# A change to a kernel

A Trainium2 kernel in raw Bass. Each change is traced through the code before it is run; then its result is given, and at the end why.

## The inputs

From the reference program:

~~~python
D_MODEL = 2048
BATCH = 1
SEQ = 128
DEPTH = 1
DEC_BATCH = 1
DEC_SEQ = 512
PAST_LEN = 256
GRID_W = 64
N_HEADS = 16
N_KV_HEADS = 4
HEAD_DIM = 128
Q_GROUP = N_HEADS // N_KV_HEADS
ATTN_WIDTH = N_HEADS * HEAD_DIM
KV_WIDTH = N_KV_HEADS * HEAD_DIM
WINDOW = 128
BLOCK = 128
CONV_WIDTH = D_MODEL // 2
CONV_KERNEL = 31
N_EXPERTS = 16
D_EXPERT = D_MODEL // 2
EC_FACTOR = 2
ROPE_BASE = 10000.0
EPS = 1e-6
N_MOD = 6
NEG = -1e30
SPLITS = (2 * CONV_WIDTH,
          2 * CONV_WIDTH + ATTN_WIDTH,
          2 * CONV_WIDTH + ATTN_WIDTH + KV_WIDTH,
          2 * CONV_WIDTH + ATTN_WIDTH + 2 * KV_WIDTH,
          2 * CONV_WIDTH + ATTN_WIDTH + 2 * KV_WIDTH + D_MODEL)
IN_COLS = 2 * CONV_WIDTH + ATTN_WIDTH + 2 * KV_WIDTH + 2 * D_MODEL
kernel_name = "hybrid_diffusion_conformer_swa_ec_step"
_drawn_inputs = setup_inputs
def setup_inputs(seed: int = 0) -> dict:
    key = jax.random.key(seed)
    ks = jax.random.split(key, 32)
    f32 = jnp.float32
    nrm = lambda k, shp, s: jax.random.normal(k, shp, f32) * s
    D = D_MODEL
    return {
        "x_prompt": nrm(ks[0], (BATCH, SEQ, D), 1.0),
        "x_sample": nrm(ks[1], (DEC_BATCH, DEC_SEQ, D), 1.0),
        "c": nrm(ks[2], (DEC_BATCH, D), 1.0),
        "cache_k": nrm(ks[3], (DEC_BATCH, DEPTH, PAST_LEN, N_KV_HEADS, HEAD_DIM), 1.0),
        "cache_v": nrm(ks[4], (DEC_BATCH, DEPTH, PAST_LEN, N_KV_HEADS, HEAD_DIM), 1.0),
        "c_ctx": nrm(ks[5], (D,), 1.0),
        "w_ada": nrm(ks[6], (DEPTH, D, N_MOD * D), 0.5 * D ** -0.5),
        "b_ada": nrm(ks[7], (DEPTH, N_MOD * D), 0.01),
        "norm1_g": 1.0 + nrm(ks[8], (DEPTH, D), 0.01),
        "w_in": nrm(ks[9], (DEPTH, D, IN_COLS), D ** -0.5),
        "conv_dw": nrm(ks[10], (DEPTH, CONV_KERNEL, CONV_WIDTH), CONV_KERNEL ** -0.5),
        "conv_dw_b": nrm(ks[11], (DEPTH, CONV_WIDTH), 0.01),
        "conv_ln_g": 1.0 + nrm(ks[12], (DEPTH, CONV_WIDTH), 0.01),
        "conv_ln_b": nrm(ks[13], (DEPTH, CONV_WIDTH), 0.01),
        "w_conv_out": nrm(ks[14], (DEPTH, CONV_WIDTH, D), CONV_WIDTH ** -0.5),
        "attn_sink": nrm(ks[15], (DEPTH, N_HEADS), 0.5),
        "w_attn_out": nrm(ks[16], (DEPTH, ATTN_WIDTH, D), ATTN_WIDTH ** -0.5),
        "w_out": nrm(ks[17], (DEPTH, D, D), D ** -0.5),
        "norm2_g": 1.0 + nrm(ks[18], (DEPTH, D), 0.01),
        "w_router": nrm(ks[19], (DEPTH, D, N_EXPERTS), D ** -0.5),
        "b_router": nrm(ks[20], (DEPTH, N_EXPERTS), 0.01),
        "w_exp_gate": nrm(ks[21], (DEPTH, N_EXPERTS, D, D_EXPERT), D ** -0.5),
        "w_exp_up": nrm(ks[22], (DEPTH, N_EXPERTS, D, D_EXPERT), D ** -0.5),
        "w_exp_down": nrm(ks[23], (DEPTH, N_EXPERTS, D_EXPERT, D), D_EXPERT ** -0.5),
        "final_norm_g": 1.0 + nrm(ks[24], (D,), 0.01),
    }
def setup_inputs(seed=0):
    import zlib
    import numpy as np
    out = dict(_drawn_inputs(seed))
    spreads = {}
    factors = {'cache_k': 6.151,
     'cache_v': 5.115,
     'b_ada': 4.327,
     'norm1_g': 5.971,
     'conv_dw_b': 8.0,
     'conv_ln_g': 8.0,
     'conv_ln_b': 8.0,
     'attn_sink': 8.0,
     'norm2_g': 8.0,
     'b_router': 8.0,
     'final_norm_g': 5.661}
    for name, (base, spread) in spreads.items():
        noise = np.random.default_rng([zlib.crc32(name.encode()), seed]).standard_normal(out[name].shape)
        drawn = base * np.exp(spread * noise) if base else spread * noise
        out[name] = __import__('jax').numpy.asarray(drawn.astype(out[name].dtype))
    for name, factor in factors.items():
        out[name] = (out[name] * factor).astype(out[name].dtype)
    return out
~~~

## The kernel

This version passes the check below. Parts that the changes do not touch are left out, as marked.

~~~python
import concourse.bass as bass
from concourse import mybir
from concourse.alu_op_type import AluOpType as ALU
F32 = mybir.dt.float32
F32R = mybir.dt.float32r
U32 = mybir.dt.uint32
ACT = mybir.ActivationFunctionType
AX = mybir.AxisListType.X
ds = bass.ds
D = 2048
KT = D // 128
NL = 512
# ... lines 13 to 15 left out
NH, NKV, HD = 16, 4, 128
# ... lines 17 to 33 left out
A1, QN, GN, SN, TN, CN, ON = 2 * KT, 24, 16, 32, 16, 8, 16
ADA = 6 * KT
U = 4
US = 8
G_Q = A1 - 2
LAG = 4
G_S = A1 + 2
# ... lines 41 to 47 left out
G_T = G_S + 3 * SN
# ... lines 49 to 56 left out
ERING = 12
LEAD = ERING - 2
# ... lines 59 to 68 left out
def build(nc, a, out):
# ... lines 70 to 86 left out
    hhi, o = at("hhi", [128, KT, N], F32R, X0)
    hlo, o = at("hlo", [128, KT, N], F32R, o)
# ... lines 89 to 126 left out
    att8, _ = at("att8", [128, 8, N], F32, o)
# ... lines 128 to 135 left out
    pt_sb, o = at("pt_sb", [128, 640], F32, o)
# ... lines 137 to 232 left out
    ps = nc.alloc_psum_tensor("ps", [128, 2, 512], F32)
    pt = nc.alloc_psum_tensor("pt", [128, 2, 512], F32)
# ... lines 235 to 238 left out
    at_d = dr("att", [NH, 128, N])
# ... lines 240 to 272 left out
    att_tr, att_pt, att_pv, att_out = sem("att_tr"), sem("att_pt"), sem("att_pv"), sem("att_out")
    att_v = sem("att_v")
    att_stored = [sem("att_stored0"), sem("att_stored1")]
    conv_done = sem("conv_done")
    th_ready, th_stored = sem("th_ready"), [sem("th_stored0"), sem("th_stored1")]
    attn_loaded, attn_hi, attn_lo = (*q_loaded, kv_loaded, values_loaded), sem("attn_hi"), sem("attn_lo")
# ... lines 279 to 283 left out
    mix_sum, mix_hi, mix_lo = sem("mix_sum"), sem("mix_hi"), sem("mix_lo")
# ... lines 285 to 316 left out
    STEPS = att_steps()
    NS = len(STEPS)
# ... lines 319 to 342 left out
    def sync_program(sp):
        def load(src, slot, use, first=False):
            if not first:
                sp.wait_ge(raw_freed[slot], 2 * use)
            sp.dma_start(raw[:, slot, :], src).then_inc(raw_loaded[slot], 16)
# ... lines 348 to 376 left out
        for i in range(SN // US):
            for k in range(US):
                slot, use = raw_use(G_S, 3, US, i, k)
                load(a["w_in"][i * US + (QN + GN + k)], slot, use)
                for b in range(2):
                    at_ = G_S + 3 * k + 1 + b
# ... lines 383 to 385 left out
        for name, first, n in (("w_attn_out", G_T, TN), ("w_conv_out", G_C, CN), ("w_out", G_O, ON)):
# ... lines 387 to 419 left out
    def pool_program(pool):
# ... lines 421 to 439 left out
        def rotate(n, dst, state=None, stored=0):
            pool.wait_ge(rope_b, n + 1)
            if state is None or stored:
# ... lines 443 to 450 left out
            if state is not None:
                pool.dma_start(state, rbs[:, NL:N]).then_inc(rope_stored, 16)
        for n in range(NKV):
            store_v(n)
        for n, src in enumerate((hhi, hlo)):
            pool.dma_start(b12_d[n], src[:, 0:KH, HALF:N]).then_inc(kept, 16)
        for n in range(NKV):
            rotate(n, kT_d[n], out["k"][n], 32 * n)
        with pool.Fori(0, NH) as n:
            rotate(n + NKV, qT_d[n], None, 16 * n + 32 * NKV)
        def load_keys(i):
            load_q(i, 0)
            pool.wait_ge(att_qk, NS * i + 10)
# ... lines 464 to 466 left out
        def load_values(i):
            pool.wait_ge(att_pv, NS * i + 1)
            settle()
            pool.dma_start(vg[:, 0:5, :], v_d[i]).then_inc(values_loaded, 16)
            pool.dma_start(vg[:, 5:7, :], a["cache_v"][i]).then_inc(values_loaded, 16)
        def load_q(i, h):
# ... lines 473 to 478 stand in the diff
                    h, j = STEPS[n]
                    if j == 0 and 0 < h and h + 1 < GROUP:
                        load_q(i, h + 1)
                    pool.wait_ge(att_out, i * NS + (n + 1) + 1)
                    settle()
                    pool.dma_start(at_d[i * GROUP + h][:, 128 * j:128 * j + 128],
                                   ao[:, n % 2, :]).then_inc(att_stored[n % 2], 16)
                    if n == NS - 2 and following is not None:
                        load_keys(following)
# ... lines 488 to 493 stand in the diff
        pool.wait_ge(rope_stored, 16 * (2 * NKV + NH))
        pool.wait_ge(v_stored, 16 * NKV)
        for m in range(CT):
            if m == CT - 1:
# ... lines 498 to 504 left out
                for n, dst in enumerate((hhi, hlo)):
# ... lines 506 to 510 left out
        for b in range(2):
            pool.wait_ge(zrow_stored[b], 16 * (CT // 2))
        for z0, t0, t1_ in ((PAD, 0, NL), (PAD + NL + 2 * PAD, NL, N)):
            pool.dma_start(zt[:, :, z0:z0 + t1_ - t0], zr_d[:, :, t0:t1_].rearrange("m p n -> p m n")).then_inc(zt_loaded, 16)
# ... lines 515 to 529 stand in the diff
        for m in range(2):
            gate_load(m, 1)
        for m in range(KT):
            pool.wait_ge(mo_ready, m + 1)
# ... lines 534 to 554 left out
        pool.wait_ge(mix_lo, KT)
# ... lines 556 to 600 left out
        pool.wait_ge(vx_stored, 16 * NKV)
        pool.wait_ge(rope_stored, 16 * (2 * NKV + NH))
# ... lines 603 to 608 left out
    def tensor_program(pe):
        def ada_unit(slot, use, u, bank, read=None):
            pe.wait_ge(raw_loaded[slot], 16 * (use + 1))
            if read is not None:
                pe.wait_ge(mod_ready, read)
            for kt in range(KT):
                g = 32 * (kt % 4)
                last = nc.tensor.matmul(bank[g:g + 32, 0:128], condw[:, kt, 30 - 2 * u:62 - 2 * u],
                                        raw[:, slot, kt * 128:kt * 128 + 128], start=u == 0 and kt < 4,
                                        stop=kt >= KT - 4, skip_group_check=True)
            last.then_inc(raw_freed[slot], 2)
# ... lines 620 to 623 left out
        def dense(d, p, dk, pk, hi, lo, k0, k1, off, kts):
            for kt in range(k0, k1):
                w = off + kt * 128
                for c in range(2):
                    o = pu[:, 2 * pk + c, 0:HALF]
                    cols = slice(c * HALF, c * HALF + HALF)
                    nc.tensor.matmul(o, whi[:, dk, w:w + 128], hi[:, kt, cols], start=kt == 0, stop=False)
                    nc.tensor.matmul(o, whi[:, dk, w:w + 128], lo[:, kt, cols], start=False, stop=False)
                    last = nc.tensor.matmul(o, wlo[:, dk, w:w + 128], hi[:, kt, cols], start=False,
                                            stop=kt == kts - 1)
            if k1 == kts:
                last.then_inc(dense_mm, 1)
# ... lines 636 to 667 left out
        for j in range(A1):
            kt, u = j // 2, j % 2
            ada_unit(*ada_use(j), u, pt[:, kt % 2, :], kt - 1 if kt > 1 and u == 0 else None)
            if kt and u == 0:
                row_out(pt[:, (kt - 1) % 2, :], rows[(kt - 1) % 2][:, :], kt, 2)
            if j == 0:
                pe.wait_ge(norm_t, 3)
                mean_over_channels(t2, ps, HALF, norm_mm)
            if j >= 5 and j % 2:
                first_units((j - 5) // 2)
        row_out(pt[:, (KT - 1) % 2, :], rows[(KT - 1) % 2][:, :], KT, 2)
# ... lines 679 to 682 left out
        def v_turn(n):
# ... lines 684 to 686 left out
            for t in range(5):
                last = nc.tensor.transpose(pt[:, t // 4, 128 * (t % 4):128 * (t % 4) + 128],
                                           vst[:, 128 * t:128 * t + 128], ident[:, :])
            last.then_inc(v_tr, 1)
        for d in range(1, NKV):
            if d >= 2:
                dense_start(d, d)
                dense(d, d, d % 2, d % 2, hhi, hlo, 0, KT, 0, KT)
# ... lines 695 to 705 left out
        for u in range(PLAIN):
            for n, b in enumerate((0, 2, 1, 3)):
                g, p = 4 * u + n, b // 2
                if n < 2:
                    if u == 0:
                        pe.wait_ge(v_read, NKV - 1 + p)
# ... lines 712 to 718 left out
                if g == 0:
                    v_turn(NKV - 1)
                    pe.sem_inc(dense_mm, SKIP)
        for v in range(FAST):
# ... lines 723 to 730 left out
            elif v - 2 < NH // 2:
                pe.wait_ge(rope_b, NKV + 2 * (v - 2) + 1)
# ... lines 733 to 752 left out
        def scores(h, j, bank, k0, k1):
            dst, rows = ps[:, bank, 0:k1 - k0], slice(128 * j, 128 * j + 128)
# ... lines 755 to 757 left out
        def qk(i, n):
            h, j = STEPS[n]
            pe.wait_ge(h_hi, keys_split(i) + n + 1)
            pe.wait_ge(h_lo, keys_split(i) + n + 1)
            pe.wait_ge(att_exp, i * NS + n + 1)
            if j < NL // 128:
                lo, hi = keys_of(j)
                scores(h, j, 0, 128 * lo, 128 * hi)
            else:
                scores(h, j, 0, NL, N).then_inc(att_qk, 1)
# ... lines 768 to 774 stand in the diff
            lo, hi = keys_of(j)
            blocks = hi - lo + 2 if j < 4 else 1
            pe.wait_ge(att_pn, i * NS + (n + 1))
            pe.wait_ge(att_out, i * NS + n + 1)
            for b in range(blocks):
# ... lines 780 to 785 stand in the diff
            vs = [*range(lo, hi), 5, 6] if j < 4 else [4]
            if n == 0:
                pe.wait_ge(values_loaded, i * 32 + 32)
            pe.wait_ge(att_pt, i * NS + (n + 1) + 1)
            for b, v in enumerate(vs):
                last = nc.tensor.matmul(pt[:, 0, 0:128], vg[:, v, :], pt_sb[:, 128 * b:128 * b + 128],
                                        start=b == 0, stop=b == len(vs) - 1)
            last.then_inc(att_pv, 1)
        def opening(c, k0, k1):
            for at_ in range(k0, k1):
# ... lines 796 to 799 left out
                nc.tensor.matmul(o, whi[:, 0, w], hhi[:, kt, cols], start=at_ == 0, stop=False)
                nc.tensor.matmul(o, whi[:, 0, w], hlo[:, kt, cols], start=False, stop=False)
                last = nc.tensor.matmul(o, wlo[:, 0, w], hhi[:, kt, cols], start=False, stop=at_ == KT - 1)
            if c and k1 == KT:
                last.then_inc(dense_mm, 1)
        for i in range(SN // US):
            for k in range(US):
                d = i * US + (QN + GN + k)
                dense_start(d, QN + GN + k, i, US)
                steps = list(range(CUT[k], CUT[k + 1]))
                parts = max(2, len(steps))
                def part(k0, k1):
                    if i == 0 and k == 0:
                        opening(1, k0, k1)
                    else:
                        dense(d, d, k % 2, k % 2, hhi, hlo, k0, k1, 0, KT)
                if i == 0 and k == 0:
# ... lines 817 to 819 left out
                    qk_past(i, 0)
                    opening(0, KH, KT)
                for x in range(parts):
                    k0, k1 = KT * x // parts, KT * (x + 1) // parts
                    after = k1 if x < 2 else k1 - 1
                    ending = k == US - 1
                    if not ending:
# ... lines 827 to 835 stand in the diff
                                 i + KT if k == 0 and x == 0 else None)
                        if ending and x == 1:
                            part(0, KT // 2)
                            if i + 1 < SN // US:
                                qk(i + 1, 0)
                                qk_past(i + 1, 0)
                            part(KT // 2, KT)
                            row_out(pt[:, 1, :], row1[:, :], i + (KT + 1), 2 * US)
# ... lines 844 to 852 stand in the diff
            dense_start(d, d)
            for kt in range(KT):
                if t == 0:
                    pe.wait_ge(attn_hi, kt + 1)
                    pe.wait_ge(attn_lo, kt + 1)
                dense(d, d, t % 2, t % 2, hhi, hlo, kt, kt + 1, 0, KT)
            if t == 1:
                pe.wait_ge(ln_sum, 1)
                mean_over_channels(ls1, ps, CO // 2, ln_mm)
            if t == 3:
                pe.wait_ge(ln_sum, 2)
                mean_over_channels(ls1, pt, CO // 2, ln_mm)
        pe.wait_ge(stage_made, 1)
        pe.wait_ge(ln_c, LN_R)
        nc.tensor.transpose(ps[0:96, 0, 0:128], stage[:, :, :, :].rearrange("p r s k -> p (r s k)"),
                            ident[:, :]).then_inc(rows_turned, 1)
        pe.wait_ge(ln_hi, CT)
        pe.wait_ge(ln_lo, CT)
        for c in range(CN):
            for b in range(2):
# ... lines 873 to 880 stand in the diff
                pe.wait_ge(x_turned, t)
                pe.wait_ge(z_turned, t)
            for q in range(5):
                last = nc.tensor.transpose(ps[:, q // 4, 128 * (q % 4):128 * (q % 4) + 128],
                                           xres[:, t % 3, 128 * q:128 * q + 128], ident[:, :])
            last.then_inc(post_tr, 1)
            if t == 0:
                pe.wait_ge(cst_sum, 1)
                nc.tensor.matmul(pt[:, 0, 0:2 * NE], ones[:, :], csum[:, :, :].rearrange("p s e -> p (s e)"),
                                 start=True, stop=True).then_inc(cst_mm, 1)
                pe.wait_ge(wrg_made, 1)
            for q in range(5):
                g, c = 32 * (q % 4), 128 * (q // 4)
                last = nc.tensor.matmul(pt[g:g + NE, 1, c:c + 128], wrg[:, q // 4, t, :],
                                        xres[:, t % 3, 128 * q:128 * q + 128], start=t == 0 and q < 4, stop=t == ON - 1,
                                        skip_group_check=True)
            last.then_inc(post_mm, 1)
# ... lines 898 to 905 stand in the diff
        for q in range(5):
            last = nc.tensor.matmul(pt[:, 0, 192 + q:193 + q], ssum[:, 128 * q:128 * q + 128], ones[:, 0:1],
                                    start=q == 0, stop=True, skip_group_check=True)
        last.then_inc(sq_mm, 1)
        pe.wait_ge(lgt_made, 2)
        nc.tensor.matmul(pu[:, 0, 0:128], lgt[:, 0:128], ident[:, :], start=True, stop=True, skip_group_check=True)
        last = nc.tensor.matmul(pu[:, 0, 128:160], lgt[:, 128:256], ident[:, 0:32], start=False, stop=True,
                                skip_group_check=True)
# ... lines 914 to 917 left out
        for q in range(5):
            last = nc.tensor.transpose(ps[0:16, q // 4, 128 * (q % 4):128 * (q % 4) + 128], lg5[:, q, :], ident[:, :])
        last.then_inc(rt_pe, 1)
        pe.wait_ge(rt_vec, RV_TOP)
        nc.tensor.transpose(pt[0:SLOTS, 0, 0:NE], vals[:, :], ident[0:16, 0:16])
        nc.tensor.transpose(pt[0:SLOTS, 0, NE:2 * NE], idxf[:, :], ident[0:16, 0:16]).then_inc(rt_pe, 1)
        def slots_turn(g, made, turn, bank):
            pe.wait_ge(xe_made, made)
            pe.wait_ge(psu_lo, turn + 1)
            for k in range(4):
                c = 128 * (4 * g + k)
                last = nc.tensor.transpose(ps[:, bank, SLOTS * k:SLOTS * k + SLOTS], xe[:, c:c + 128],
                                           ident[0:SLOTS, 0:SLOTS])
            last.then_inc(psu_mm, 1)
        def hid_turn(made, turn, bank):
            pe.wait_ge(hid_done, made)
            pe.wait_ge(psu_lo, turn + 1)
            for k in range(4):
                last = nc.tensor.transpose(ps[:, bank, SLOTS * k:SLOTS * k + SLOTS], hid[:, 128 * k:128 * k + 128],
                                           ident[0:SLOTS, 0:SLOTS])
            last.then_inc(psu_mm, 1)
        def expert(e, following):
            for j in range(EU):
# ... lines 941 to 949 left out
                for b in range(2):
                    k = 2 * (j % 8 if h < 2 else j % 4) + b
                    hi, lo = (xhi[:, k, :], xlo[:, k, :]) if h < 2 else (hthi[:, k, :], htlo[:, k, :])
                    for left, ring in ((hi, ehi), (hi, elo), (lo, ehi)):
                        for c in range(2):
                            w = 1024 * b + 512 * c
                            last = nc.tensor.matmul(pu[0:SLOTS, 2 * (h % 2) + c, :], left, ring[:, j % AHEAD, w:w + 512],
                                                    start=k == 0 and left is hi and ring is ehi,
                                                    stop=k == kts - 1 and left is lo)
# ... lines 959 to 963 left out
                if following and 18 <= j < 22:
# ... lines 965 to 979 left out
    def scalar_program(act):
        def split_hi(slot, use, d, dk):
            act.wait_ge(raw_loaded[slot], 16 * (use + 1))
            act.wait_ge(dense_mm, d_done(d))
            nc.scalar.copy(whi[:, dk, :], raw[:, slot, :]).then_inc(hi_ready, 1)
            act.wait_ge(hi_ready, d + 1)
            act.sem_inc(raw_freed[slot], 1)
        def ada_read_out(slot, use, bank, row):
            act.wait_ge(raw_freed[slot], 2 * use + 2)
            nc.scalar.copy(row, bank[:, 0:128]).then_inc(ada_read, 1)
        for freed in (att_exp, att_pt, att_out):
# ... lines 991 to 999 left out
        def first_hi(d):
            act.wait_ge(first_loaded[d], 16)
            nc.scalar.copy(whi[:, d, :], wfirst[:, d, :]).then_inc(hi_ready, 1)
# ... lines 1003 to 1007 left out
        def modulated_hi(kt):
            act.wait_ge(xn_ready, kt + 1)
            nc.scalar.copy(hhi[:, kt, :], xin[:, kt, :]).then_inc(h_hi, 1)
# ... lines 1011 to 1017 left out
        def ahead(i, k, body, first, stride, d0, count, nxt):
            if isinstance(i, int) and i * body + k + 2 >= count:
                if nxt is None:
                    return None
                m = i * body + k + 2 - count
                return (*raw_use(nxt, 1, U, 0, m), d0 + count + m)
            return (*raw_use(first, stride, body, i, k + 2), i * body + (d0 + k + 2))
        scalar_program.ahead = ahead
# ... lines 1026 to 1034 left out
        def v_tokens(n):
# ... lines 1036 to 1038 left out
            nc.scalar.copy(vtk[:, 0:640], pt[:, :, :].rearrange("p b n -> p (b n)")[:, 0:640]).then_inc(v_tok, 1)
        def block_hi(g, b, pair):
# ... lines 1041 to 1043 left out
            nc.scalar.copy(bhi[:, g % 3, :], blk[b]).then_inc(sp_hi, 1)
        def plain_hi(g):
            block_hi(g, (0, 2, 1, 3)[g % 4], g // 4)
        def sum_hi(v, n):
# ... lines 1048 to 1050 left out
            nc.scalar.copy(bhi[:, g % 3, :], src).then_inc(sp_hi, 1)
        FORMS = ("T1", "T3", "T2", "T4")
        def form_hi(form, k):
            act.wait_ge(t_made, KH * FORMS.index(form) + k + 1)
            nc.scalar.copy(half(form, True)[:, k, :], made(form, k)).then_inc(t_hi, 1)
# ... lines 1056 to 1060 left out
        def first_sum(v):
# ... lines 1062 to 1064 left out
            else:
                act.wait_ge(v_stored, 16 * NKV)
                act.wait_ge(vx_stored, 16 * NKV)
            nc.scalar.copy(e1[:, :], banks(v)[0]).then_inc(e1_made, 1)
        def sigmoid(m):
            v = NH // 2 + m
            act.wait_ge(rope_out, NKV + NH + 1)
            act.wait_ge(rope_stored, 16 * (2 * NKV + NH))
# ... lines 1073 to 1077 left out
        split_hi(*raw_use(G_Q, 1, U, 0, 2), 2, 0)
        v_out(0)
        split_hi(*raw_use(G_Q, 1, U, 0, 3), 3, 1)
# ... lines 1081 to 1132 left out
        split_hi(*raw_use(G_S, 3, US, 0, 0), QN + GN, 0)
        sigmoid(CT - 1)
        def keys_hi(i):
# ... lines 1136 to 1138 left out
            nc.scalar.copy(khi[:, :], ktg[:, :]).then_inc(h_hi, 1)
        def query_hi(i, n):
            h, j = STEPS[n]
            if j == 0:
                act.wait_ge(q_loaded[h % 2], (2 * i + (h // 2 + 1)) * 16)
            act.wait_ge(att_qk, i * NS + n + 6)
            nc.scalar.copy(qhi[:, 128 * j:128 * j + 128], qh[:, h % 2, 128 * j:128 * j + 128]).then_inc(h_hi, 1)
        def softmax(i, n):
            h, j = STEPS[n]
            lo, hi = keys_of(j)
            w = 128 * (hi - lo)
            act.wait_ge(att_nm, i * NS + (n + 1))
            head = ds(i * GROUP + h, 1)
            if j < 4:
# ... lines 1153 to 1155 left out
                nc.scalar.activation(pe_[:, w:w + PAST], ps[:, 1, 0:PAST], ACT.Exp, bias=nm[:, 0:1], scale=SCALE,
                                     accum_out=dn[:, 2:3]).then_inc(att_exp, 1)
            else:
                nc.scalar.activation(pe_[:, 0:NC], ps[:, 0, 0:NC], ACT.Exp, bias=nm[:, 0:1], scale=SCALE,
                                     accum_out=dn[:, 0:1])
                nc.scalar.activation(dn[:, 1:2], sinks[:, head], ACT.Exp, bias=nm[:, 0:1]).then_inc(att_exp, 1)
        def turned(i, n):
            h, j = STEPS[n]
            lo, hi = keys_of(j)
            w = 128 * (hi - lo + 2) if j < 4 else 128
            act.wait_ge(att_tr, i * NS + (n + 1) + 1)
            last = nc.scalar.copy(pt_sb[:, 0:min(w, 512)], pt[:, 0, 0:min(w, 512)])
            if w > 512:
                last = nc.scalar.copy(pt_sb[:, 512:w], ps[:, 1, 0:w - 512])
            last.then_inc(att_pt, 1)
        def head_out(i, n):
            act.wait_ge(att_pv, i * NS + (n + 2))
            use = i * (NS // 2) + n // 2
            if use:
                act.wait_ge(att_stored[n % 2], use * 16)
            nc.scalar.copy(ao[:, n % 2, :], pt[:, 0, 0:128]).then_inc(att_out, 1)
        def stage_s(i):
            def next_unit(k):
                slot, use, d2 = ahead(i, k, US, G_S, 3, QN + GN, SN, G_T)
                split_hi(slot, use, d2, k % 2)
            for k in range(US):
                steps = list(range(CUT[k], CUT[k + 1]))
                if k == 0 and i == 0:
# ... lines 1184 to 1187 left out
                    split_hi(*raw_use(G_S, 3, US, 0, 1), QN + GN + 1, 1)
                parts = max(2, len(steps))
                for x in range(parts):
# ... lines 1191 to 1193 left out
                    if k == US - 1 and x == 0 and i + 1 < SN // US:
# ... lines 1195 to 1197 left out
                    if k == US - 1 and x == 1:
                        at_ = G_S + 3 * k + 1 + x
                        ada_read_out(at_ % RAW, at_ // RAW + i * (3 * US // RAW), pt[:, 1, :], row1[:, :])
                        if i + 1 < SN // US:
                            softmax(i + 1, 0)
                    if steps:
                        head_out(i, n)
                        if n + 2 < NS:
                            query_hi(i, n + 2)
                    if x == parts - 1:
                        act.wait_ge(dense_mm, i * US + (QN + GN + k + 1 + CREDIT))
# ... lines 1209 to 1211 left out
                        nc.scalar.activation(th[:, :].rearrange("p (c n) -> p c n", c=2),
                                             pu[:, 2 * (k % 2):2 * (k % 2) + 2, 0:HALF], ACT.Tanh,
                                             scale=0.5).then_inc(th_ready, 1)
                        act.wait_ge(th_ready, i * US + (k + 1))
# ... lines 1216 to 1228 stand in the diff
            for m in range(CT):
                act.wait_ge(ln_c, 1 + m + 1)
                if m >= 2:
                    act.wait_ge(ln_sum2, m - 1)
# ... lines 1233 to 1236 left out
        def ln_swish():
            act.wait_ge(ln_c, LN_RSTD)
            for m in range(CT):
# ... lines 1240 to 1250 left out
                nc.scalar.copy(ahi[:, m, :], row[:, 0:N]).then_inc(ln_hi, 1)
        def finish_split(t, base_d, first, n_next, n):
            if t + 2 < n:
                split_hi(*raw_use(first, 1, U, 0, t + 2), base_d + t + 2, t % 2)
            elif n_next is not None:
                split_hi(*raw_use(n_next, 1, U, 0, t + 2 - n), base_d + t + 2, t % 2)
        for t in range(TN):
            act.wait_ge(dense_mm, D_T + t + 1 + CREDIT)
            finish_split(t, D_T, G_T, G_C, TN)
# ... lines 1260 to 1265 left out
        for m in range(KT):
            act.wait_ge(mix_sum, m + 1)
            nc.scalar.copy(hhi[:, m, :], (lt2 if m % 2 else lt1)[:, 0:N]).then_inc(mix_hi, 1)
# ... lines 1269 to 1271 left out
        flat = ps[:, :, :].rearrange("p b n -> p (b n)")[:, 0:N].rearrange("p (t c) -> p t c", c=128)
        def tokens_out(t):
# ... lines 1274 to 1276 left out
            nc.scalar.copy(xst[:, t % 2, :, :], flat).then_inc(x_turned, 1)
# ... lines 1278 to 1288 left out
        for g, w in ((0, 256), (64, 128)):
            last = nc.scalar.copy(lgt[g:g + NE, 0:w], pt[g:g + NE, 1, 0:w])
# ... lines 1291 to 1295 left out
        def unit_hi(e, j):
            slot = (j + LEAD) % ERING
            act.wait_ge(slot_loaded[slot], 32 * e + (16 * (j // ERING + 1) + used_slot(slot)))
            nc.scalar.copy(ehi[:, j % AHEAD, :], ering[:, slot, :]).then_inc(ex_hi, 1)
        def turned_hi(dst, turn, bank):
            act.wait_ge(psu_mm, turn + 1)
            nc.scalar.copy(dst, ps[:, bank, 0:4 * SLOTS].rearrange("p (k s) -> p k s", k=4)).then_inc(psu_hi, 1)
# ... lines 1303 to 1310 left out
        def expert(e, following):
            for j in range(EU):
# ... lines 1313 to 1316 left out
                if following or j + AHEAD < EU:
# ... lines 1318 to 1321 left out
                if following and 18 <= j < 22:
# ... lines 1323 to 1362 left out
    def vector_program(vec):
# ... lines 1364 to 1368 left out
        def split_lo(slot, use, d, dk):
            vec.wait_ge(hi_ready, d + 1)
            nc.vector.tensor_tensor(wlo[:, dk, :], raw[:, slot, :], whi[:, dk, :].bitcast(F32),
                                    ALU.subtract).then_inc(lo_ready, 1)
            vec.wait_ge(lo_ready, d + 1)
            vec.sem_inc(raw_freed[slot], 1)
        ahead = scalar_program.ahead
# ... lines 1376 to 1407 left out
        def first_lo(d):
            vec.wait_ge(hi_ready, d + 1)
            nc.vector.tensor_tensor(wlo[:, d, :], wfirst[:, d, :], whi[:, d, :].bitcast(F32),
                                    ALU.subtract).then_inc(lo_ready, 1)
# ... lines 1412 to 1417 left out
        for kt in range(KT):
# ... lines 1419 to 1428 left out
            nc.vector.tensor_tensor(hlo[:, kt, :], xin[:, kt, :], hhi[:, kt, :].bitcast(F32),
                                    ALU.subtract).then_inc(h_lo, 1)
        def lower(g, src):
# ... lines 1432 to 1434 left out
            nc.vector.tensor_tensor(blo[:, g % 2, :], src, bhi[:, g % 3, :].bitcast(F32), ALU.subtract).then_inc(sp_lo, 1)
# ... lines 1436 to 1448 left out
        def form_lo(form, k, n):
            vec.wait_ge(t_hi, n + 1)
            nc.vector.tensor_tensor(half(form, False)[:, k, :], made(form, k), half(form, True)[:, k, :].bitcast(F32),
                                    ALU.subtract).then_inc(t_lo, 1)
# ... lines 1453 to 1492 left out
        def sums_first(v):
# ... lines 1494 to 1496 left out
            if v == 0:
                vec.wait_ge(dense_mm, NKV + CREDIT)
            nc.vector.tensor_tensor(stmp[:, :], blk[a21], blk[3], ALU.add).then_inc(s_made, 1)
        def sums_next(v):
# ... lines 1501 to 1503 left out
            nc.vector.tensor_tensor(blk[a21], blk[a11], blk[a21], ALU.subtract).then_inc(s_made, 1)
            fast_lo(v, 0)
            vec.wait_ge(s_made, 4 * v + 2)
            nc.vector.tensor_tensor(blk[a11], stmp[:, :], blk[a11], ALU.subtract).then_inc(s_made, 1)
        def sums_last(v):
# ... lines 1509 to 1512 left out
            nc.vector.tensor_tensor(blk[a11], blk[a12], blk[a11], ALU.subtract).then_inc(s_made, 1)
# ... lines 1514 to 1541 left out
        vec.wait_ge(dense_mm, NKV + CREDIT)
# ... lines 1543 to 1572 left out
        for v in range(FAST):
# ... lines 1574 to 1588 left out
            if turns:
                vec.wait_ge(rope_b, NKV + 2 * before + 1)
# ... lines 1591 to 1603 left out
            if turns:
                vec.wait_ge(rope_b, NKV + 2 * before + 2)
# ... lines 1606 to 1633 left out
        def maxima(i, n):
# ... lines 1635 to 1639 left out
            v = i * (4 * NS) + 4 * n
            if j < 4:
                nc.vector.reduce_max(mx[:, 0:1], ps[:, 1, 0:PAST], AX).then_inc(att_v, 1)
# ... lines 1643 to 1645 left out
                nc.vector.tensor_tensor_reduce(out=sm[:, 0:w], in0=ps[:, 0, 0:w], in1=mask[:, m0:m0 + w], scale=1.0,
                                               scalar=mx[:, 0:1], op0=ALU.add, op1=ALU.max,
                                               accum_out=mx[:, 1:2]).then_inc(att_v, 1)
            else:
                nc.vector.reduce_max(mx[:, 1:2], ps[:, 0, 0:NC], AX).then_inc(att_v, 2)
# ... lines 1651 to 1653 left out
        def keys_lo(i):
            vec.wait_ge(h_hi, keys_split(i))
            nc.vector.tensor_tensor(klo[:, :], ktg[:, :], khi[:, :].bitcast(F32), ALU.subtract).then_inc(h_lo, 1)
        def query_lo(i, n):
            h, j = STEPS[n]
            rows = slice(128 * j, 128 * j + 128)
            vec.wait_ge(h_hi, keys_split(i) + n + 1)
            nc.vector.tensor_tensor(qlo[:, h % 2, rows], qh[:, h % 2, rows], qhi[:, rows].bitcast(F32),
                                    ALU.subtract).then_inc(h_lo, 1)
        def normalise(i, n):
            h, j = STEPS[n]
            lo, hi = keys_of(j)
            w = 128 * (hi - lo) + PAST if j < 4 else NC
            v = i * (4 * NS) + 4 * n
            vec.wait_ge(att_exp, i * NS + (n + 1) + 1)
# ... lines 1669 to 1672 left out
            vec.wait_ge(att_tr, i * NS + n + 1)
            nc.vector.tensor_scalar(pe_[:, 0:w], pe_[:, 0:w], rd[:, 1:2], None, ALU.mult).then_inc(att_pn, 1)
        def conv(i, k, part, parts):
            m_off = k // 4
            lo_ = (k % 4) * 8
            taps_ = list(range(lo_, min(lo_ + 8, TAPS)))
            a0, a1 = len(taps_) * part // parts, len(taps_) * (part + 1) // parts
            for x in taps_[a0:a1]:
                tap = TAPS - 1 - x
                done = i * (2 * TAPS) + (m_off * TAPS + x)
                zb = i * (2 * ZW) + (m_off * ZW + tap)
                w = taps[:, :, :].rearrange("p m t -> p (m t)")[:, ds(i * (2 * TAPS) + (m_off * TAPS + tap), 1)]
                vec.wait_ge(conv_done, done + 1)
                if x == 0:
                    nc.vector.tensor_scalar(ctmp[:, :], ztf[:, ds(zb, CO)], w, convp[:, 0, ds(i * 2 + m_off, 1)],
                                            ALU.mult, ALU.add).then_inc(conv_done, 1)
                else:
                    dst = ctmp[:, :] if tap else ztf[:, ds(zb, CO)]
                    nc.vector.scalar_tensor_tensor(out=dst, in0=ztf[:, ds(zb, CO)], scalar=w, in1=ctmp[:, :],
                                                   op0=ALU.mult, op1=ALU.add).then_inc(conv_done, 1)
# ... lines 1693 to 1701 left out
        def stage_s(i):
            def next_unit(k):
                slot, use, d2 = ahead(i, k, US, G_S, 3, QN + GN, SN, G_T)
                split_lo(slot, use, d2, k % 2)
            for k in range(US):
                steps = list(range(CUT[k], CUT[k + 1]))
                parts = max(1, len(steps))
                for x in range(parts):
# ... lines 1710 to 1713 left out
                    if steps and (i == 0 or steps[x]):
                        maxima(i, steps[x])
                        if 1 < steps[x] + 1 < NS:
                            query_lo(i, steps[x] + 1)
                        normalise(i, steps[x])
                    if i == 0 and k == 0:
                        if x == 0:
                            split_lo(*raw_use(G_S, 3, US, 0, 1), QN + GN + 1, 1)
                    if x == 0 and k:
                        next_unit(k - 1)
                    if k == US - 1 and i + 1 < SN // US:
# ... lines 1725 to 1728 left out
                        conv(i, k, 0, 2)
                        normalise(i + 1, 0)
                        conv(i, k, 1, 2)
                    elif i == 0 and k == 1:
                        if x == 0:
                            conv_rows()
# ... lines 1735 to 1758 stand in the diff
        def finish_split(t, base_d, first, n_next, n):
            if t + 2 < n:
                split_lo(*raw_use(first, 1, U, 0, t + 2), base_d + t + 2, t % 2)
            elif n_next is not None:
                split_lo(*raw_use(n_next, 1, U, 0, t + 2 - n), base_d + t + 2, t % 2)
# ... lines 1764 to 1774 left out
        def ln_centre():
            vec.wait_ge(ln_mm, 1)
            ln_link(nc.vector.tensor_scalar(ls2[:, 0:CO].rearrange(c2, c=2), ps[:, :, 0:CO // 2], D / CW, None,
                                            ALU.mult))
            for m in range(CT):
                ln(nc.vector.tensor_tensor(zt[:, m, 0:CO], zt[:, m, 0:CO], ls2[:, 0:CO], ALU.subtract))
# ... lines 1781 to 1789 left out
        def ln_rstd():
            vec.wait_ge(ln_mm, 2)
            ln_link(nc.vector.tensor_scalar(ls1[:, 0:CO].rearrange(c2, c=2), pt[:, :, 0:CO // 2], D / CW, EPS,
# ... lines 1793 to 1803 left out
        def ln_low():
            for m in range(CT):
                vec.wait_ge(ln_hi, m + 1)
                row = lt2 if m % 2 else lt1
                nc.vector.tensor_tensor(alo[:, m, :], row[:, 0:N], ahi[:, m, :].bitcast(F32),
                                        ALU.subtract).then_inc(ln_lo, 1)
        vec.wait_ge(attn_lo, KT)
        for t in range(TN):
# ... lines 1812 to 1821 left out
            finish_split(t, D_T, G_T, G_C, TN)
# ... lines 1823 to 1830 left out
        for m in range(KT):
            p = D_T + TN + m
            vec.wait_ge(dense_mm, p + 1 + CREDIT)
            use = KT // 2 + m // 2 + 1
            vec.wait_ge(gl_loaded[m % 2], 16 * use)
            vec.wait_ge(ml_loaded[m % 2], 16 * (m // 2 + 1))
            row = (lt2 if m % 2 else lt1)[:, 0:N]
            if m >= 2:
                vec.wait_ge(mix_hi, m - 1)
# ... lines 1840 to 1844 left out
            vec.wait_ge(mix_hi, m + 1)
            nc.vector.tensor_tensor(hlo[:, m, :], row, hhi[:, m, :].bitcast(F32), ALU.subtract).then_inc(mix_lo, 1)
            if m % 2:
                finish_split(m // 2, D_T + TN, G_C, G_O, CN)
            if m == 0:
                vec.wait_ge(rows_turned, 1)
                nc.vector.tensor_copy(rowsb[:, :], ps[0:96, 0, 0:128]).then_inc(rows_out, 1)
# ... lines 1852 to 1957 left out
        def unit_lo(e, j):
            vec.wait_ge(ex_hi, e * EU + (j + 1))
            slot = (j + LEAD) % ERING
            nc.vector.tensor_tensor(elo[:, j % AHEAD, :], ering[:, slot, :], ehi[:, j % AHEAD, :].bitcast(F32),
                                    ALU.subtract).then_inc(ex_lo, 1)
        def turned_lo(dst, hi, turn, bank):
            vec.wait_ge(psu_hi, turn + 1)
            nc.vector.tensor_tensor(dst, ps[:, bank, 0:4 * SLOTS].rearrange("p (k s) -> p k s", k=4), hi.bitcast(F32),
                                    ALU.subtract).then_inc(psu_lo, 1)
# ... lines 1967 to 2102 left out
        both = np.concatenate([g, u], axis=3).reshape(2 * KT, 128, 1024)
# ... lines 2104 to 2148 left out
~~~

## The check

Each version is built for the chip and then run in the instruction-level simulator with its race detector on. The run must end, and the outputs must be finite and agree with the reference within bounds. A version can fail by a data race, a semaphore race, a deadlock, NaN or inf, wrong values, a read of memory that it has not written, or a refusal by the build. The simulator fills memory that was never written with NaN and refuses most reads of bytes that still belong to an earlier tile.

## Change 1, to the kernel above

~~~diff
--- before.py
+++ after.py
@@ -473,6 +473,9 @@
             pool.wait_ge(att_qk, NS * i + 5 * h + 5)
             settle()
             pool.dma_start(qh[:, h % 2, :], qT_d[i * GROUP + h]).then_inc(q_loaded[h % 2], 16)
+        def load_attn(m):
+            pool.dma_start(att8[:, 2 * (m % 4):2 * (m % 4) + 2, :],
+                           at_d[2 * m:2 * m + 2].rearrange("h p n -> p h n")).then_inc(attn_loaded[m % 4], 16)
         def stage_s(i, following):
             for k in range(US):
                 for n in range(CUT[k], CUT[k + 1]):
@@ -488,6 +491,11 @@
                 if k == US - 1 and following is not None:
                     load_values(following)
                     load_q(following, 1)
+                if k == US - 1 and following is None:
+                    for b in range(2):
+                        pool.wait_ge(att_stored[b], 16 * (NKV * NS // 2))
+                    for m in range(4):
+                        load_attn(m)
                 pool.wait_ge(th_ready, i * US + (k + 1))
                 settle()
                 pool.dma_start(th_d[i * US + k], th[:, :]).then_inc(th_stored[k % 2], 16)
@@ -515,15 +523,11 @@
         with pool.Fori(0, NKV - 1) as i:
             stage_s(i, i + 1)
         stage_s(NKV - 1, None)
-        for b in range(2):
-            pool.wait_ge(att_stored[b], 16 * (NKV * NS // 2))
         def gate_load(m, which):
             pool.dma_start(gl[:, m % 2, :], th_d[which * KT + m]).then_inc(gl_loaded[m % 2], 16)
-        for m in range(KT // 2):
-            if m >= 4:
-                pool.wait_ge(attn_lo, 2 * (m - 3))
-            pool.dma_start(att8[:, 2 * (m % 4):2 * (m % 4) + 2, :],
-                           at_d[2 * m:2 * m + 2].rearrange("h p n -> p h n")).then_inc(attn_loaded[m % 4], 16)
+        for m in range(4, KT // 2):
+            pool.wait_ge(attn_lo, 2 * (m - 3))
+            load_attn(m)
         for b in range(2):
             pool.wait_ge(th_stored[b], 16 * (SN // 2))
         pool.wait_ge(attn_lo, KT)
@@ -768,7 +772,8 @@
         def qk_past(i, n):
             h, j = STEPS[n]
             if j < NL // 128:
-                pe.wait_ge(att_pt, i * NS + n + 1)
+                if n and wide(n - 1):
+                    pe.wait_ge(att_pt, i * NS + n + 1)
                 scores(h, j, 1, N, N + PAST).then_inc(att_qk, 1)
         def turn(i, n):
             h, j = STEPS[n]
@@ -780,6 +785,8 @@
                 last = nc.tensor.transpose(pt[:, 0, 128 * b:128 * b + 128] if b < 4 else ps[:, 1, 0:128],
                                            pe_[:, 128 * b:128 * b + 128], ident[:, :])
             last.then_inc(att_tr, 1)
+        def wide(n):
+            return STEPS[n][1] in (1, 2)
         def pv(i, n):
             h, j = STEPS[n]
             lo, hi = keys_of(j)
@@ -827,9 +834,11 @@
                         part(k0, after)
                     n = steps[x] if steps else None
                     if steps:
-                        turn(i, n)
                         if n + 1 < NS:
                             qk(i, n + 1)
+                            if not wide(n):
+                                qk_past(i, n + 1)
+                        turn(i, n)
                     if x < 2:
                         at_ = G_S + 3 * k + 1 + x
                         ada_unit(at_ % RAW, at_ // RAW + i * (3 * US // RAW), 2 * k + x, pt[:, 1, :],
@@ -844,9 +853,9 @@
                     else:
                         part(after, k1)
                     if steps:
-                        if n + 1 < NS:
+                        pv(i, n)
+                        if n + 1 < NS and wide(n):
                             qk_past(i, n + 1)
-                        pv(i, n)
         D_T = QN + GN + SN
         for t in range(TN):
             d = D_T + t
@@ -873,8 +882,6 @@
                 d, p = D_T + TN + c, D_T + TN + 2 * c + b
                 dense_start(d, p)
                 dense(d, p, c % 2, b, ahi, alo, 0, CT, b * CT * 128, CT)
-        pe.wait_ge(mix_hi, KT)
-        pe.wait_ge(mix_lo, KT)
         def post(t):
             pe.wait_ge(res_done, t + 1)
             if t:
@@ -898,8 +905,15 @@
         for t in range(ON):
             d, p = D_T + TN + CN + t, D_T + TN + 2 * CN + t
             dense_start(d, p)
-            dense(d, p, t % 2, t % 2, hhi, hlo, 0, KT, 0, KT)
-            if t:
+            if t == 0:
+                pe.wait_ge(mix_hi, KT - 2)
+                pe.wait_ge(mix_lo, KT - 2)
+                dense(d, p, 0, 0, hhi, hlo, 0, KT - 2, 0, KT)
+                pe.wait_ge(mix_hi, KT)
+                pe.wait_ge(mix_lo, KT)
+                dense(d, p, 0, 0, hhi, hlo, KT - 2, KT, 0, KT)
+            else:
+                dense(d, p, t % 2, t % 2, hhi, hlo, 0, KT, 0, KT)
                 post(t - 1)
         post(ON - 1)
         pe.wait_ge(res_sum, ON)
@@ -1216,13 +1230,16 @@
                         act.sem_inc(psum_free[k % 2], 1)
                     if steps and n + 1 < NS:
                         softmax(i, n + 1)
-                    if x == parts - 1:
+                    if x == parts - 1 and (i < SN // US - 1 or k < US - 1):
                         next_unit(k)
         for i in range(SN // US):
             stage_s(i)
         D_T = QN + GN + SN
         act.wait_ge(dense_mm, D_T + CREDIT)
         for m in range(KT):
+            if m == KT // 2:
+                slot, use, d2 = ahead(SN // US - 1, US - 1, US, G_S, 3, QN + GN, SN, G_T)
+                split_hi(slot, use, d2, (US - 1) % 2)
             act.wait_ge(attn_loaded[m // 2 % 4], 16 * (m // 8 + 1) + 32 * NKV)
             nc.scalar.copy(hhi[:, m, :], att8[:, m % 8, :]).then_inc(attn_hi, 1)
         def ln_squares():
@@ -1735,24 +1752,33 @@
                         if x < 2:
                             conv(i, 0, x, 2)
                         else:
-                            conv(i, 1, 0, 1)
+                            conv(i, 1, 0, 2)
+                    elif i == 0 and k == 2:
+                        if x == 0:
+                            conv(i, 1, 1, 2)
+                        else:
+                            conv(i, 2, x - 1, 2)
                     elif i or k:
                         conv(i, k, x, parts)
             first = i * (2 * US) + A1
             add_bias(i + (KT + 1), slice(first, first + 2 * US) if isinstance(i, int) else ds(first, 2 * US), pt[:, 1, :],
                      2 * US)
-            next_unit(US - 1)
+            if i < SN // US - 1:
+                next_unit(US - 1)
         for i in range(SN // US):
             stage_s(i)
         D_T = QN + GN + SN
+        for m in range(KT):
+            if m == KT // 2:
+                slot, use, d2 = ahead(SN // US - 1, US - 1, US, G_S, 3, QN + GN, SN, G_T)
+                split_lo(slot, use, d2, (US - 1) % 2)
+            vec.wait_ge(attn_hi, m + 1)
+            nc.vector.tensor_tensor(hlo[:, m, :], att8[:, m % 8, :], hhi[:, m, :].bitcast(F32),
+                                    ALU.subtract).then_inc(attn_lo, 1)
         vec.wait_ge(mod_ready, KT + SN // US)
         nc.vector.tensor_scalar(ghalf[:, :, :], mod[:, 2 * KT:3 * KT, :], 0.5, None, ALU.mult)
         link(nc.vector.scalar_tensor_tensor(out=gsc[:, :, :], in0=mod[:, 4 * KT:5 * KT, :], scalar=1.0,
                                             in1=norms[:, 1, :, :], op0=ALU.add, op1=ALU.mult))
-        for m in range(KT):
-            vec.wait_ge(attn_hi, m + 1)
-            nc.vector.tensor_tensor(hlo[:, m, :], att8[:, m % 8, :], hhi[:, m, :].bitcast(F32),
-                                    ALU.subtract).then_inc(attn_lo, 1)
         for r, src in enumerate((mod[:, 3 * KT:4 * KT, :], gsc[:, :, :], mod[:, 5 * KT:6 * KT, :])):
             last = nc.vector.tensor_copy(stage[:, r, :, :], src.rearrange("p k s -> p s k"))
         last.then_inc(stage_made, 1)
~~~

### Trace

1. Hunks in order.
- Pool gains `load_attn(m)`, which reads `at_d` into `att8` and increments `attn_loaded[m % 4]`.
- The last `stage_s` (`following is None`) waits on `att_stored` and loads m = 0..3 before the unit 7 `th_ready` wait. The tail loads only m = 4..7.
- PE: `qk_past` keeps its `att_pt` wait only after a wide step. `wide(n)` is new. The order becomes qk(n+1), qk_past(n+1) if step n is narrow, turn(n), ..., pv(n), then qk_past(n+1) if step n is wide. This touches ps banks 0 and 1 and pt bank 0.
- PE: the `mix_hi`/`mix_lo` waits move into output unit t = 0, which is split at KT-2.
- Scalar: the last `next_unit` moves to m = 8 of the attention split.
- Vector: the same move is made, `conv` is redistributed for i = 0 at k = 1 and 2, and the `hlo` loop moves ahead of `mod_ready` and `ghalf`.

2. Pool counts. `NS` is 4 heads by 5 blocks = 20, so each parity stores 10 per i and 40 in all. `16 * (NKV * NS // 2)` = 640 is the full total. The n loop for k = 7 precedes the new block, so every store is already issued. The completed total covers the `at_d` read-after-write.

3. Which semaphores are shared? `attn_loaded` is `(*q_loaded, kv_loaded, values_loaded)`. Each q semaphore gets 2 x 16 per i, or 128 after four. `values_loaded` gets 32 per i, also 128. The scalar wait `16 * (m // 8 + 1) + 32 * NKV` is 144, then 160. Could a new increment meet an old attention wait? Every `att_out` is complete through `att_stored`, and that follows the last query and value waits. The `kv_loaded` waiter is left out, but keys must be split before those outputs exist.

4. What does early `att8` overwrite? It is 8 x 640 x 4 = 20480 bytes at `o`, and its end is discarded, so the buffers of lines 128-135 and perhaps `pt_sb` lie under it. `pt_sb` was last read by pv(19), which precedes its store. Queries, keys and probabilities are equally dead. The deciding layout lines are left out; buffers of the last gate and convolution unit (`th`, `ctmp`) are not shown to lie there. This stays the least visible spot.

5. Reuse of `att8`: load m = 4 rewrites rows 0 and 1 after `attn_lo >= 2`; m = 7 rewrites rows 6 and 7 after `attn_lo >= 8`. Each vector subtraction also follows its scalar copy through `attn_hi`, so both readers are finished.

6. qk(n+1) before turn(n). Its wait on `att_exp` is i*20+n+2. With the initial increment that means softmax(n) is complete. It has read ps bank 1, and maxima(n) was finished before it through `att_nm`. Both ps banks are then free of step n readers.

7. Could PE now stall? qk(n+1) needs `h_hi` and `h_lo` for query n+1. Scalar runs `query_hi(i, n + 2)` in the part for n, so query n+1 is made in the part for n-1, before softmax(n). Vector runs query_lo(n+1) before normalise(n). For n = 0, query 1 is prepared on omitted lines. Nothing printed on these paths waits for turn(n); the old turn(n) already needed normalise(n), which follows softmax(n). No cycle appears.

8. Bank 1, narrow n. For n = 0 (j = 0), qk_past(1) writes `ps[:, 1, 0:256]`, then turn(0) writes four blocks in pt bank 0 only. For n = 3 (j = 3), step 4 has no past part. For n = 4 (j = 4), qk_past(5) writes bank 1 and turn(4) writes one pt block. Vector may read ps while scalar reads pt; the banks differ.

9. Bank 1, wide n. For n = 1, qk(2) fills bank 0. turn(1) puts its fifth block in `ps[:, 1, 0:128]`. turned(1) copies it and increments `att_pt`. pv(1) waits for that, and qk_past(2) waits again on `att_pt` >= i*20+3, the same event. Vector cannot begin maxima(2) on an `att_qk` count that only qk_past(2) supplies, as steps 2 and 3 have j below 4. `keys_of` is left out; a width of 640 for j = 1, 2 agrees with a one-block window.

10. Across groups, qk_past(i+1, 0) has no `att_pt` wait. The last wide step is 17, and qk_past(18) waited for its copy explicitly. qk(i+1, 0) needs softmax(19). Bank 1 is idle.

11. `pe_` is rewritten by softmax(n+1), behind head_out(n) on the scalar queue. head_out(n) waits for pv(n), which is after turn(n). `qhi` reuse waits on `att_qk`, whose increment still follows both score pieces of a step.

12. Delayed split: ahead(3, 7) gives 24+7+2-32 = 1, so d2 = D_T+1, buffer 1. Scalar does it after `attn_hi` 8 and vector after its eighth subtraction. Unit D_T was split at k = 6. Its raw slot does not depend on T0's matmuls. T0 on PE needs D_T's weights and the sixteen blocks, not D_T+1's weights. Scalar m = 8 then needs pool load 4, which needs `attn_lo` 2, already reached. There is no cycle.

13. Moving the `hlo` loop ahead of `mod_ready`: each `attn_hi` follows `dense_mm >= D_T + CREDIT`, so old `hhi`/`hlo` readers are complete. `ghalf` and `gsc` still follow their `mod_ready` wait. `stage_made` comes later, but PE waits for it only after T, and nothing in the vector's attention loop needs it.

14. Convolution: k = 1 does taps 0-7 in two halves, then 8-11 at x = 2. k = 2 does 12-15 at x = 0, then `conv(i, 2, x - 1, 2)` as 16-19 and 20-23. This requires three parts at k = 2. CUT is left out; three at k = 1 was already required, and 20 steps over seven units fit six threes and a two. `conv_done` runs in order.

15. Output unit 0: blocks 0..13 need `mix_hi`/`mix_lo` 14, and blocks 14, 15 need 16. Its weights are split at m = 13. It writes pu banks 0 and 1, last read by mix m = 14. That read must be covered by `dense_start(d, p)`, whose body is omitted, but C units reuse the same pairs through that call with no other printed wait. m = 15 reads banks 2 and 3. `start` occurs only at kt = 0, and one `dense_mm` increment comes at kts.

16. No failing line is found. The riskiest access is the early `att8` load, ordered after attention by `pool.wait_ge(att_stored[b], 16 * (NKV * NS // 2))`; the omitted layout and CUT leave some doubt. The forecast is a pass.

Verdict before the run: it passes the check (chance of passing: 80 in 100).

### Result

The version passed the check. It also gave the right result on a Trainium2 chip.

## Why change 1 passed

A near version failed with a data race:

~~~text
PsumBankConflict: PSUM bank conflict (core 0): Activation READ(pt) and the earlier PE WRITE(pt) both use PSUM bank 7, partitions 0-31, and nothing orders them: the earlier instruction is PE instruction #4145 and engine Activation is only synchronized with PE instructions through #4136.
Prior Instruction I-6666 :  PE Matmult out=[dt.float32@pt_set+512:[[1024, 32], [1, 128]]] in=[dt.float32@raw_52_set+1024:[[8192, 128], [1, 128]], dt.float32@condw_71_set+524:[[992, 128], [1, 32]]] start_tensor_calc=False stop_tensor_calc=False tile_size=(128, 32) tile_position=(0, 0) 
[cut]
~~~

From that version to this one:

~~~diff
--- before.py
+++ after.py
@@ -773,4 +773,6 @@
             h, j = STEPS[n]
             if j < NL // 128:
+                if n and wide(n - 1):
+                    pe.wait_ge(att_pt, i * NS + n + 1)
                 scores(h, j, 1, N, N + PAST).then_inc(att_qk, 1)
         def turn(i, n):
@@ -781,7 +783,9 @@
             pe.wait_ge(att_out, i * NS + n + 1)
             for b in range(blocks):
-                last = nc.tensor.transpose(pt[:, 0, 128 * b:128 * b + 128] if b < 4 else pt[:, 1, 256:384],
+                last = nc.tensor.transpose(pt[:, 0, 128 * b:128 * b + 128] if b < 4 else ps[:, 1, 0:128],
                                            pe_[:, 128 * b:128 * b + 128], ident[:, :])
             last.then_inc(att_tr, 1)
+        def wide(n):
+            return STEPS[n][1] in (1, 2)
         def pv(i, n):
             h, j = STEPS[n]
@@ -833,5 +837,6 @@
                         if n + 1 < NS:
                             qk(i, n + 1)
-                            qk_past(i, n + 1)
+                            if not wide(n):
+                                qk_past(i, n + 1)
                         turn(i, n)
                     if x < 2:
@@ -850,4 +855,6 @@
                     if steps:
                         pv(i, n)
+                        if n + 1 < NS and wide(n):
+                            qk_past(i, n + 1)
         D_T = QN + GN + SN
         for t in range(TN):
@@ -1174,5 +1181,5 @@
             last = nc.scalar.copy(pt_sb[:, 0:min(w, 512)], pt[:, 0, 0:min(w, 512)])
             if w > 512:
-                last = nc.scalar.copy(pt_sb[:, 512:w], pt[:, 1, 256:256 + w - 512])
+                last = nc.scalar.copy(pt_sb[:, 512:w], ps[:, 1, 0:w - 512])
             last.then_inc(att_pt, 1)
         def head_out(i, n):
~~~

The easiest place to break is the fifth transpose block of a wide step (j = 1, 2). There `hi - lo + 2` is 5, and pt bank 0 holds only four blocks. This version puts the fifth in `ps[:, 1, 0:128]`. Three lines protect that bank: `if not wide(n):` keeps `qk_past(i, n + 1)` from being issued before `turn(i, n)`. After a wide step it follows `pv(i, n)`, and `pe.wait_ge(att_pt, i * NS + n + 1)` covers scalar's copy.

The near version used `pt[:, 1, 256:384]` and scored the past keys early. After `turn`, PE issues `ada_unit(..., pt[:, 1, :], ...)`, whose sixteen matmuls all write that bank. Scalar's copy waits only for `att_tr`, so nothing orders it with them. The message names an Activation read of pt and PE matmul #4145 with a `condw` operand, in bank 7, partitions 0-31. Synchronization reaches only #4136, likely the last transpose. The reader is likely the second copy in `turned`, since `ada_read_out` waits on `raw_freed`. Disjoint columns do not help. The deciding rule, in the message and the PSUM skill page, is that two engines must be ordered per bank and 32-partition quadrant.

The trace in hindsight. The forecast was right. Step 9 decided it, with steps 8 and 10 for narrow steps and the group boundary: the fifth block's copy precedes the next past scores. The trace never compared `turn` with the following `ada_unit`; the printed lines close that, because `turn` now leaves pt bank 1 alone. Step 16 ranked the early `att8` load as riskiest, while the near run shows the tight place was the fifth block's bank. Steps 4, 9, 14 and 15 leaned on unprinted layout, `keys_of`, `CUT` and `dense_start`, step 3 on the `kv_loaded` waiter, and step 7 on query 1's preparation. The pass in the simulator and the right result on the chip settle those doubts for this version.

To carry over. When PE work is reordered around a transpose that spills into a second PSUM bank, list every PE write to that bank issued before the reader's completion wait, disjoint columns included, and find the semaphore that orders each one.
